# A change to a kernel

A Trainium2 kernel in raw Bass. Each change is traced through the code before it is run; then its result is given, and at the end why.

## The inputs

From the reference program:

~~~python
D_MODEL = 1024
BATCH = 1
SEQ = 256
DEPTH = 2
CTX_LEN = 256
GRID_W = 64
N_HEADS = 16
HEAD_DIM = D_MODEL // N_HEADS
D_FF = 2816
N_MIXERS = 2
NA_KH_MAX = 8
NA_KW = 16
NA_QC = 16
NA_KBW = 2 * NA_KW
CONV_W = 3
ROPE_BASE = 10000.0
N_MOD = 9
N_NA_LAYERS = (DEPTH + N_MIXERS - 1) // N_MIXERS
N_CONV_LAYERS = DEPTH // N_MIXERS
DN_ALPHA = (2.0 * DEPTH) ** 0.25
DN_BETA = (8.0 * DEPTH) ** -0.25
LN_EPS = 1e-6
N_META = 16
CHUNK = 128
PAD = CHUNK
ROPE_THETA = 10000.0
EPS = 1e-6
LB_FLOOR = 1e-30
RET_HEADS = 4
RET_DK = 128
RET_DV = 256
HG_HEADS = 8
HG_DK = 128
HG_DV = 128
DA_HEADS = 8
DA_DH = 64
DA_DV = 2 * DA_DH
N_BRANCH = 3
BRANCH_WIDTH = 1024
Q_BLOCK = 128
MASK_VALUE = -1e30
RET_QK_W = RET_HEADS * RET_DK
RET_V_W = RET_HEADS * RET_DV
HG_K_W = HG_HEADS * HG_DK
HG_V_W = HG_HEADS * HG_DV
DA_QK_W = DA_HEADS * 2 * DA_DH
DA_V_W = DA_HEADS * DA_DV
IN_WIDTH = sum(IN_SPLITS)
F32 = jnp.float32
_drawn_inputs = setup_inputs
def setup_inputs(seed=0):
    out = dict(first_inputs(seed))
    for name, value in second_inputs(seed + 1).items():
        if name != "x":
            out[name + "_2"] = value
    return out
def setup_inputs(seed=0):
    import zlib
    import numpy as np
    out = dict(_drawn_inputs(seed))
    spreads = {}
    factors = {'na_rpb': 26.951,
     'hg_lb_2': 13.119,
     'da_subln_g_2': 4.827,
     'norm_ffn_g_2': 2.842,
     'ffn_conv_b_2': 5.51,
     'norm_final_g_2': 8.114}
    for name, (base, spread) in spreads.items():
        noise = np.random.default_rng([zlib.crc32(name.encode()), seed]).standard_normal(out[name].shape)
        drawn = base * np.exp(spread * noise) if base else spread * noise
        out[name] = jnp.asarray(drawn.astype(out[name].dtype))
    for name, factor in factors.items():
        out[name] = (out[name] * factor).astype(out[name].dtype)
    return out
~~~

## The kernel

This version passes the check below. Parts that the changes do not touch are left out, as marked.

~~~python
from contextlib import ExitStack
import math
import numpy as np
import concourse.bass as bass
from concourse import mybir
F32 = mybir.dt.float32
F32R = mybir.dt.float32r
I32 = mybir.dt.int32
ALU = mybir.AluOpType
ACT = mybir.ActivationFunctionType
AX = mybir.AxisListType
P = 128
# ... lines 13 to 16 left out
SEQ = 256
# ... lines 18 to 20 left out
T2 = N_META + SEQ
# ... lines 22 to 29 left out
FIRST_PLACE = (0, 2, 1, 3)
# ... lines 31 to 33 left out
GRID_W, GRID_H = 64, SEQ // 64
RH = 4
HH = 8
DH = 8
# ... lines 38 to 116 left out
def gemm_steps(w):
    steps = []
    def add(name, units, src, layer=0, t0=0, T=SEQ, kch=SHALLOW, unroll=False):
        steps.append(dict(name=name, units=units, src=src, layer=layer, t0=t0, T=T, kch=kch, unroll=unroll))
    def plain(ap, col0=0):
        v = ap.rearrange("(k p) n -> p k n", p=P)
        def src(u, k0, nk):
# ... lines 124 to 127 left out
    def paired(ap, first, second):
        v = ap.rearrange("(k p) n -> p k n", p=P)
        def src(u, k0, nk):
# ... lines 131 to 133 left out
    for layer in range(DEPTH):
        for r in range(3):
            T = T1 if (layer, r) == (0, 0) else SEQ
            if r != 1:
                half = 0 if r == 0 else 1
# ... lines 139 to 155 left out
    for layer in range(DEPTH):
# ... lines 157 to 183 left out
    U, S = 0, 0
# ... lines 185 to 196 left out
RPB_W = 128
def two_block_kernel(nc, w, tokens, meta, cols_d, const1_d, const2_d, rpb_d, rpb_skew, out_d):
    steps, n_chunks = gemm_steps(w)
    ctx = ExitStack()
    with ctx:
# ... lines 202 to 214 left out
        R = Region(base)
# ... lines 216 to 223 left out
        ones = R.take("ones", [P, P])
# ... lines 225 to 231 left out
        A = Region(common_end)
# ... lines 233 to 261 left out
        NQ = A4.take("NQ", [P, KT, SEQ])
# ... lines 263 to 273 left out
        UP = A5.take("UP", [P, KT, SEQ + 2])
        CV = A5.take("CV", [P, KT, SEQ])
        A5.at = max(A5.at, e1_end)
        con2 = Region(arena // 32 * 32 - 4 * NC2 - 32).take("con2", [P, NC2])
        B = Region(common_end)
# ... lines 279 to 290 left out
        EX = B.take("EX", [P, KT, T2])
        MI = B.take("MI", [P, 24, T2])
        MJ = B.take("MJ", [P, 8, T2])
# ... lines 294 to 309 left out
        PS = ctx.enter_context(nc.psum_tensor("PS", [P, 8, PW], F32))
# ... lines 311 to 320 left out
        s_chunk = sem("chunks_multiplied")
        s_ada = sem("ada_parts_multiplied")
        s_free = sem("units_evacuated")
        s_act = sem("act_epilogue")
# ... lines 325 to 354 left out
        for s in steps:
            s["act0"], s["mid0"], s["hid0"], s["gb0"], s["part0"] = act, mid, hid, gb, parts
            s["wide"] = s["name"] in ("glu", "res") and s["T"] == SEQ
# ... lines 358 to 364 left out
        def gate_sums(p):
            return GU[:, 2 * p:2 * p + 2, SEQ:2 * SEQ]
# ... lines 367 to 376 left out
        def behind(eng, s, split, epilogue, second=None, between=None, after=None, ahead_of=None):
            def two(i, first=False):
                for p in range(2):
                    u = 2 * i + p
                    *early, (S_last, slot_last, nk_last, more) = ahead(s, i, p)
                    for S, slot, nk, wanted in early:
# ... lines 383 to 423 left out
        def sm(name, c=0):
            names = ("ag", "ag_", "gate", "gate_", "xg", "xb", "ab", "ab_", "lbm0", "lbm1", "olb0", "olb1",
                     "sub", "lam", "t0", "t1", "t2", "t3")
            at = names.index(name + "_" * c) * KT
            return small[:, at:at + KT]
        def smcol(name, n, c=0, w=1):
            names = ("ag", "ag_", "gate", "gate_", "xg", "xb", "ab", "ab_", "lbm0", "lbm1", "olb0", "olb1",
                     "sub", "lam", "t0", "t1", "t2", "t3")
            return small[:, bass.ds(names.index(name + "_" * c) * KT + n, w)]
        turns_done, pairs_done = [0], [0]
        SUM_BANK, VAR_BANK, COL_BANK, ROW_BANK = 4, 5, 5, 6
        def bank(p, j, n=1):
            return PS[:, 2 * p + j:2 * p + j + n, :]
        def ones_pair(b, src, T, v):
            for k in (2 * v, 2 * v + 1):
                last = nc.tensor.matmul(PS[:, b, 0:T], ones[:], src[:, k, 0:T], start=(k == 0), stop=(k == KT - 1))
            return last
        def keep_busy(pe, n, bank=2):
            for _ in range(n):
                nc.tensor.matmul(PS[:, bank, 0:2 * P].rearrange("p (a t) -> p a t", a=2), ones[:], bc(ident, 2),
# ... lines 444 to 446 left out
        def ones_sum(dst, src, n):
            for k in range(n):
                last = nc.tensor.matmul(dst, ones[:], src[:, k, :], start=(k == 0), stop=(k == n - 1))
# ... lines 450 to 458 left out
        def gate_room(s, n):
            if s["name"] == "gate" and s["tile"] == 16:
                return MI[:, bass.ds(16 + n, 2), :]
# ... lines 462 to 493 left out
        s_dx = sem("da_masked_and_max")
# ... lines 495 to 515 left out
        s_osq = sem("head_squared")
        s_filled = sem("first_gate_tile_multiplied")
        s_fill = sem("gate_logits_copied")
        s_oms = sem("head_square_sum")
        s_oln = sem("head_log")
# ... lines 521 to 545 left out
        def half_first(layer, n):
            return 6 * layer + 2 * n
# ... lines 548 to 553 left out
        def head_rdev(n, half):
            if n == 0:
                return MJ[:, 2 * half:2 * half + 2, :]
            return (MJ[:, 0:8, :] if n == 1 else MI[:, 16:24, :])[:, 4 * half:4 * half + 4, :]
        def pair_rdev(n, v):
            if n == 0:
                return bc(MJ[:, v, :], 2)
            return (MJ[:, 0:8, :] if n == 1 else MI[:, 16:24, :])[:, 2 * v:2 * v + 2, :]
        def tail_logs(act, layer, n, half):
            rs = head_rdev(n, half)
            bias, scale = epsc[:, 0:1], 1.0 / (256 if n == 0 else 128)
            if n < 2:
                act.wait_ge(s_oms, oms_first(layer, n) + 2 * half + 2)
                b, w_ = ((2, 0)[half], 2) if n == 0 else (4 * half, 4)
# ... lines 568 to 577 stand in the diff
            act.wait_ge(s_oln, half_first(layer, n) + (2 if n == 2 else half + 1))
            rs = head_rdev(n, half)
            nc.scalar.activation(rs, rs, ACT.Exp, scale=-0.5).then_inc(s_ord, 1)
        def tail_high(act, layer, n, v):
            act.wait_ge(s_ot, pair_first(layer, n) + v + 1)
            nc.scalar.copy(OH[:, 2 * v:2 * v + 2, :], EX[:, 2 * v:2 * v + 2, :]).then_inc(s_oth, 1)
        def tail_scale(dve, layer, n, v):
            dve.wait_ge(s_ord, half_first(layer, n) + v // 2 + 1)
            y = EX[:, 2 * v:2 * v + 2, :]
# ... lines 587 to 591 left out
        def tail_low(dve, layer, n, v):
            dve.wait_ge(s_oth, pair_first(layer, n) + v + 1)
            t = slice(2 * v, 2 * v + 2)
            nc.vector.tensor_tensor(OL[:, t, :], EX[:, t, :], OH[:, t, :].bitcast(F32),
                                    ALU.subtract).then_inc(s_tail_low, 1)
        def values_pe(pe, s, n):
            t0, wd = CHUNKS[n]
            src = (MI[:, 8:16, :], MJ, MI[:, 16:24, :])[s["values"]]
# ... lines 600 to 603 left out
            for f in range(KT):
                last = nc.tensor.transpose(PS[0:wd, 4 + f // 4, (f % 4) * P:(f % 4 + 1) * P],
                                           src[:, f, t0:t0 + wd], ident)
            last.then_inc(s_vt, 1)
        def values_act(act, s, n):
            t0, wd = CHUNKS[n]
            act.wait_ge(s_vt, 3 * (3 * s["layer"] + s["values"]) + n + 1)
            nc.scalar.copy(VT[0:wd, n, :].rearrange("p (a t) -> p a t", a=2), PS[0:wd, 4:6, :]).then_inc(s_vc, 1)
        def rope_first(s):
            return 24 * s["layer"] + (8 if s["at"] == 7168 else 0)
        def rope_pe(pe, s, tiles, freed):
# ... lines 615 to 617 left out
            for u in tiles:
                if first + u >= 2:
                    pe.wait_ge(s_rope1, first + u - 1)
                nc.tensor.matmul(PS[:, 6 + u % 2, 0:T2], rot, MI[:, u, :], start=True, stop=True).then_inc(s_rot, 1)
        def rope_dve(dve, s, tiles):
            first = rope_first(s)
            sin = cc("sin_d" if s["at"] == 7168 else "sin_r")
            for u in tiles:
# ... lines 626 to 628 left out
                nc.vector.tensor_tensor(EX[:, u % 2, :], PS[:, 6 + u % 2, 0:T2], sin,
                                        ALU.mult).then_inc(s_rope1, 1)
            for u in tiles:
                dve.wait_ge(s_rope1, first + u + 1)
                dve.wait_ge(s_ropec, first + u + 1)
                nc.vector.tensor_tensor(MI[:, u, :], MI[:, u, :], EX[:, u % 2, :], ALU.add).then_inc(s_rope2, 1)
        def rope_pool(pool, s, n):
            first = rope_first(s)
            cos = cc("cos_d" if s["at"] == 7168 else "cos_r")
            for u in range(n):
                pool.wait_ge(s_rot, first + u + 1)
                nc.gpsimd.tensor_tensor(MI[:, u, :], MI[:, u, :], cos, ALU.mult).then_inc(s_ropec, 1)
        def ret_pe(pe, layer, U_end, early):
            pe.wait_ge(s_free, U_end + 2)
            u0, hh0 = 3 * RH * layer, tail_first(layer, 0)
            pe.wait_ge(s_rope2, 24 * layer + 8)
            pe.wait_ge(s_vc, 3 * (3 * layer + 1))
            for u in range(3 * RH):
                h, n = divmod(u, 3)
                t0, wd = CHUNKS[n]
                if u >= 4:
                    pe.wait_ge(s_rd, u0 + u - 3)
                nc.tensor.matmul(PS[0:wd, ret_bank(u), 0:T2 - t0], MI[:, 4 + h, t0:t0 + wd], MI[:, h, t0:T2],
                                 start=True, stop=True).then_inc(s_rs, 1)
            def square_sum(h):
                pe.wait_ge(s_osq, hh0 + h + 1)
                ones_sum(PS[:, (2, 3, 0, 1)[h], 0:T2], MI[:, 8 + 2 * h:10 + 2 * h, :], 2).then_inc(s_oms, 1)
            for h in range(RH):
                pe.wait_ge(s_rd, u0 + 3 * (h if h < 2 else RH - 1) + 3)
# ... lines 658 to 665 left out
            early(0)
            square_sum(RH - 1)
            early(1)
            early(2)
            early(3)
            pe.wait_ge(s_oln, half_first(layer, 0) + 2)
# ... lines 672 to 675 left out
        def ret_act(act, layer, early_split, early_gate):
            for h in range(RH):
                act.wait_ge(s_oev, evac_first(layer, 0) + h + 1)
                b = ret_out_bank(h)
                nc.scalar.activation(MI[:, 8 + 2 * h:10 + 2 * h, :], PS[:, b:b + 2, 0:T2],
                                     ACT.Square).then_inc(s_osq, 1)
            tail_logs(act, layer, 0, 0)
            early_split(0)
            tail_logs(act, layer, 0, 1)
            tail_exps(act, layer, 0, 0)
            tail_exps(act, layer, 0, 1)
            early_split(1)
            early_gate(0)
            tail_high(act, layer, 0, 0)
            early_split(2)
            tail_high(act, layer, 0, 1)
            tail_high(act, layer, 0, 2)
            early_gate(1)
            tail_high(act, layer, 0, 3)
            early_split(3)
# ... lines 696 to 700 left out
        def ret_dve(dve, link, layer, early_split, early_gate):
            u0 = 3 * RH * layer
            dve.wait_ge(s_dec, RH * (layer + 1))
            for h in range(RH):
                for n, (t0, wd) in enumerate(CHUNKS):
                    dve.wait_ge(s_rs, u0 + 3 * h + n + 1)
# ... lines 707 to 710 left out
            hh0 = tail_first(layer, 0)
            for h in range(RH):
                dve.wait_ge(s_o, hh0 + h + 1)
                b = ret_out_bank(h)
                nc.vector.tensor_tensor(EX[:, 2 * h:2 * h + 2, :], PS[:, b:b + 2, 0:T2],
                                        MI[:, 16 + 2 * h:18 + 2 * h, :], ALU.mult).then_inc(s_oev, 1)
            early_split(0)
            tail_scale(dve, layer, 0, 0)
            tail_scale(dve, layer, 0, 1)
            early_split(1)
            early_gate(0)
            tail_scale(dve, layer, 0, 2)
            tail_low(dve, layer, 0, 0)
            early_split(2)
            tail_scale(dve, layer, 0, 3)
            tail_low(dve, layer, 0, 1)
            tail_low(dve, layer, 0, 2)
            early_gate(1)
            tail_low(dve, layer, 0, 3)
# ... lines 730 to 735 stand in the diff
        def lambda_act(act, layer):
            act.wait_ge(s_lams, layer + 1)
            nc.scalar.activation(sm("t1")[:, 0:2], PS[:, 6, 0:2], ACT.Exp).then_inc(s_lame, 1)
        def lambda_products(layer):
            lp = COLS["lam"] + 4 * layer
# ... lines 741 to 750 left out
        def da_bank(h):
            return 5 + 2 * (h % 2)
        def da_weights(u):
            return flat(MG[:, 2 + 2 * (u % 2):4 + 2 * (u % 2), :])
        def da_pe(pe, s, U_end, early):
            layer = s["layer"]
            pe.wait_ge(s_free, U_end + 2)
            u0, hh0 = DU * layer, tail_first(layer, 2)
            rope_pe(pe, s, (14, 15), U_end + 2)
            pe.wait_ge(s_vc, 3 * (3 * layer + 3))
            def scores(u):
                h, n = DA[u]
                b, w_ = 2 * (u % 2), da_width(u)
                if u >= 2:
                    pe.wait_ge(s_dx, u0 + u - 1)
                pe.wait_ge(s_rope2, 24 * layer + 17 + (h if n < 2 else 4 * h + 3))
                if n < 2:
                    for m in range(2):
                        r = slice(64 * m, 64 * m + 64)
                        last = nc.tensor.matmul(PS[:, b + m, 0:w_], MI[r, h, n * P:(n + 1) * P], MI[r, 8 + h, 0:w_],
                                                start=True, stop=True)
                else:
                    for x in range(4):
                        for m in range(2):
                            r = slice(64 * m, 64 * m + 64)
                            last = nc.tensor.matmul(PS[32 * x:32 * x + 32, b + m, 0:T2],
                                                    MI[r, 4 * h + x, T2 - 32:T2], MI[r, 8 + 4 * h + x, :],
                                                    start=True, stop=True)
                last.then_inc(s_ds, 1)
            def outs(u):
                h, n = DA[u]
                pe.wait_ge(s_dc, u0 + u + 1)
                if n == 0 and h >= 2:
                    pe.wait_ge(s_osq, hh0 + h - 1)
# ... lines 785 to 787 left out
                for c in range(n + 1):
                    last = nc.tensor.matmul(PS[:, da_bank(h), n * P:(n + 1) * P], VT[:, c, f],
# ... lines 790 to 793 left out
                for c, (k0, kw) in enumerate(CHUNKS):
                    at = c * P + 32 * (h % 4) + 16
                    last = nc.tensor.matmul(PS[:, da_bank(h), SEQ:T2], VT[0:kw, c, f], RS[0:kw, h // 4, at:at + 16],
                                            start=(c == 0), stop=(c == 2))
                last.then_inc(s_o, 1)
            def transposes(u):
                pe.wait_ge(s_dw, u0 + u + 1)
                if u:
                    pe.wait_ge(s_dc, u0 + u)
                for c in range(DA[u][1] + 1):
# ... lines 804 to 809 stand in the diff
                if t >= 6 and DA[t - 6][1] < 2:
# ... lines 811 to 827 stand in the diff
            def weights_free(u):
                x = u - 2 if DA[u - 2][1] < 2 else u - 4
                if x >= 0 and DA[x][1] < 2:
                    h, n = DA[x]
                    if n:
                        act.wait_ge(s_o, hh0 + h + 1)
                    else:
                        act.wait_ge(s_dp, DH * layer + h + 1)
            for t in range(DU + 7):
                if 5 <= t < DU + 5:
                    u = t - 5
                    h, n = DA[u]
                    act.wait_ge(s_dt, u0 + u + 1)
                    if n < 2:
                        weights_free(u)
                        nc.scalar.copy(da_weights(u)[:, 0:(n + 1) * P], PS[:, 4, 0:(n + 1) * P]).then_inc(s_dc, 1)
                    else:
                        nc.scalar.copy(RS[:, h, 0:2 * P], PS[:, 4, 0:2 * P])
                        nc.scalar.copy(RS[0:N_META, h, 2 * P:3 * P],
                                       PS[0:N_META, 4, 2 * P:3 * P]).then_inc(s_dc, 1)
                if 2 <= t < DU + 2:
                    u = t - 2
                    act.wait_ge(s_dx, u0 + u + 1)
                    for m in range(2):
                        e = MJ[:, 2 * (u % 4) + m, 0:da_width(u)]
                        last = nc.scalar.activation(e, e, ACT.Exp, bias=dst[:, u % 4, m:m + 1], scale=-1.0,
                                                    accum_out=dst[:, u % 4, 2 + m:3 + m])
                    last.then_inc(s_de, 1)
# ... lines 856 to 887 stand in the diff
                    w_ = da_width(u)
                    dve.wait_ge(s_de, u0 + u + 1)
                    st = dst[:, u % 4, :]
                    link(nc.vector.reciprocal(st[:, 2:4], st[:, 2:4]))
                    if u >= 2:
                        dve.wait_ge(s_dt, u0 + u - 1)
# ... lines 894 to 898 left out
                if 1 <= t <= DU:
                    u = t - 1
                    n, w_ = DA[u][1], da_width(u)
                    dve.wait_ge(s_ds, u0 + u + 1)
                    if u >= 4:
                        dve.wait_ge(s_dw, u0 + u - 3)
                    mask = con2[:, C2["dmask"] + n * T2:C2["dmask"] + n * T2 + w_]
                    for m in range(2):
                        last = nc.vector.tensor_tensor_reduce(MJ[:, 2 * (u % 4) + m, 0:w_],
                                                              PS[:, 2 * (u % 2) + m, 0:w_], mask,
# ... lines 909 to 918 stand in the diff
            for v in range(4):
                tail_low(dve, layer, 2, v)
                if v < 2:
                    tail_scale(dve, layer, 2, v + 2)
        NL = len(LEVELS)
        Q_, CBT, K_ = MI[:, 0:8, :], MI[:, 8:16, :], MI[:, 16:24, :]
# ... lines 925 to 970 left out
        def hg_pe(pe, layer, U_end, early):
# ... lines 972 to 976 left out
            early(0)
            for n in range(NL):
                if n == 1:
                    early(1)
# ... lines 981 to 984 left out
            early(2)
            pe.wait_ge(s_hk, NPICK * (layer + 1))
            pe.wait_ge(s_ha, a + HA_LEVEL + NL + 2)
            for n in range(2):
                for h in range(HH):
                    last = nc.tensor.transpose(PS[:, 2 * n + h // 4, (h % 4) * P:(h % 4 + 1) * P],
                                               EX[:, h, n * P:(n + 1) * P], ident)
# ... lines 992 to 999 left out
            early(3)
            pe.wait_ge(s_hd, d + HDV)
            pe.wait_ge(s_hp, p + HPO)
            u0 = tail_first(layer, 1)
# ... lines 1004 to 1016 left out
            def square_sums(v):
                pe.wait_ge(s_osq, u0 + v + 1)
                for x in range(2):
                    last = nc.tensor.matmul(PS[:, hg_out_bank(v) + x, 0:T2], ones[:], QB[:, 2 * v + x, :],
                                            start=True, stop=True)
                last.then_inc(s_oms, 1)
# ... lines 1023 to 1029 left out
            pe.wait_ge(s_oln, half_first(layer, 1) + 1)
# ... lines 1031 to 1037 left out
        def hg_logs(act, layer):
            act.wait_ge(s_hf, 4 * (layer + 1))
            nc.scalar.activation(EX[:], EX[:], ACT.Ln)
# ... lines 1041 to 1044 left out
        def level_exps(act, layer, n):
            act.wait_ge(s_hr, NL * layer + n + 1)
            act.wait_ge(s_hp, HPO * layer + 2 + n)
            x = (EX, MJ)[n % 2]
# ... lines 1049 to 1057 left out
        def hg_act(act, layer, early_split, early_gate, early_logits):
# ... lines 1059 to 1067 left out
            nc.scalar.activation(EX[:, :, 0:2 * P], EX[:, :, 0:2 * P], ACT.Exp).then_inc(s_ha, 1)
            for n in range(2):
                act.wait_ge(s_ht, t + LEVEL_PE + n + 1)
                nc.scalar.copy(KDT[:, n, :].rearrange("p (a t) -> p a t", a=2),
                               PS[:, 2 * n:2 * n + 2, :]).then_inc(s_ha, 1)
            early_split(0)
            early_gate(0)
            early_gate(1)
            early_split(1)
            for v in range(4):
                act.wait_ge(s_oev, evac_first(layer, 1) + v + 1)
                b = hg_out_bank(v)
                nc.scalar.activation(QB[:, 2 * v:2 * v + 2, :], PS[:, b:b + 2, 0:T2], ACT.Square).then_inc(s_osq, 1)
            tail_logs(act, layer, 1, 0)
            early_split(2)
            tail_logs(act, layer, 1, 1)
            tail_exps(act, layer, 1, 0)
            tail_exps(act, layer, 1, 1)
            early_split(3)
# ... lines 1087 to 1092 left out
        def left_exponents(pool, layer, n):
# ... lines 1094 to 1099 left out
            left, _, _ = halves((EX, MJ)[n % 2][:], LEVELS[n])
# ... lines 1101 to 1128 left out
        def hg_gates(dve, link, layer, n):
# ... lines 1130 to 1139 left out
            link(nc.vector.tensor_scalar(EX[:, n:n + 2, :], f, 2.0 ** -60, None, ALU.max))
            nc.vector.tensor_scalar(f, f, 2.0 ** 60, 1.0, ALU.mult, ALU.min).then_inc(s_hf, 1)
        def hg_cumulate(dve, link, layer):
            dve.wait_ge(s_ha, HAC * layer + 1)
            link(nc.vector.tensor_tensor(CBT, CBT, EX[:], ALU.add))
# ... lines 1145 to 1156 left out
        def right_exponents(dve, layer, n):
# ... lines 1158 to 1163 left out
            _, er, _ = halves((EX, MJ)[n % 2][:], LEVELS[n])
            _, cr, ref = halves(CBT, LEVELS[n])
            nc.vector.tensor_tensor(er, cr, ref, ALU.subtract).then_inc(s_hr, 1)
        def level_operands(dve, layer, n):
            s = LEVELS[n]
            el, er, _ = halves((EX, MJ)[n % 2][:], s)
# ... lines 1170 to 1178 left out
        def hg_dve(dve, link, layer, early_split, early_gate):
# ... lines 1180 to 1194 left out
            def pick_level(n, c):
# ... lines 1196 to 1202 left out
                for t0, wd, src in parts:
                    src = src.rearrange("p a (h t) -> p (a h) t", t=wd)
                    mask = con2[0:wd, m:m + wd].bitcast(I32)
                    last = nc.vector.copy_predicated(right_half(AM[0:wd, :, t0:t0 + wd], s),
                                                     bc(right_half(mask, s), HH), right_half(src, s))
                last.then_inc(s_hk, 1)
            def end_exponents():
                c2 = CBT[:, :, 0:2 * P].rearrange("p h (c t) -> p h c t", c=2)
                ref = bass.AP(c2.tensor, c2.offset + P - 1, [c2.ap[0], [T2, KT], [P, 2], [0, P]])
                e2 = EX[:, :, 0:2 * P].rearrange("p h (c t) -> p h c t", c=2)
# ... lines 1213 to 1237 left out
            early_split(0)
# ... lines 1239 to 1241 left out
            u0 = tail_first(layer, 1)
            for v in range(4):
                dve.wait_ge(s_o, u0 + v + 1)
# ... lines 1245 to 1281 left out
        def na_values_act(act, h):
            n, a = divmod(h, 2)
            act.wait_ge(s_nvt, h + 1)
            nc.scalar.copy(NV[:, n, a * PW:(a + 1) * PW], PS[:, SUM_BANK, :]).then_inc(s_nvc, 1)
# ... lines 1286 to 1353 left out
        def na_act(act):
            for t in range(NU + 9):
# ... lines 1356 to 1359 left out
                if 5 <= t < NU + 5:
                    u = t - 5
                    if u % 4 != 1:
# ... lines 1363 to 1365 left out
                        nc.scalar.copy(PT[:, u % 4, :], PS[:, 2 + u % 2, :]).then_inc(s_nc, 1)
# ... lines 1367 to 1371 left out
                if t >= 12 and t % 4 == 0:
                    hp = (t - 12) // 4
                    act.wait_ge(s_no, 2 * hp + 2)
                    nc.scalar.copy(XH[:, hp, 0:SEQ], PS[:, 6 + hp % 2, 0:SEQ]).then_inc(s_no_high, 1)
        def na_dve(dve, link):
            for t in range(NU + 9):
# ... lines 1378 to 1399 left out
                if t < NU:
# ... lines 1401 to 1405 left out
                    b = TBZ[:, at:at + SEQ]
                    b = bass.AP(b.tensor, b.offset, [b.ap[0], [NH * 6 * GRID_W - at, 2], [1, SEQ]])
# ... lines 1408 to 1415 left out
        def na_low(dve, hp):
            dve.wait_ge(s_no_high, hp + 1)
            nc.vector.tensor_tensor(XL[:, hp, 0:SEQ], PS[:, 6 + hp % 2, 0:SEQ], XH[:, hp, 0:SEQ].bitcast(F32),
                                    ALU.subtract).then_inc(s_no_low, 1)
        def na_pool(pool):
            cos = bc(con1[:, C1["cos"]:C1["cos"] + SEQ], 2)
# ... lines 1422 to 1430 left out
        def rms_pe_pair(pe, m, v):
            if m and v == 3:
                pe.wait_ge(s_sqacc, 5 * m)
                nc.tensor.matmul(PS[:, VAR_BANK, 0:T2], ones[:], rms_squares(m)[:, 0, :], start=True, stop=False)
# ... lines 1435 to 1443 left out
        def rms_act(act, m):
# ... lines 1445 to 1449 left out
            if m < 4:
                for k in range(0, KT, 2):
                    act.wait_ge(s_rmod, KT * m + k + 2)
                    nc.scalar.copy(NHh[:, k:k + 2, :], TN[:, k:k + 2, :]).then_inc(s_rxh, 1)
# ... lines 1454 to 1467 left out
        def _(sp):
# ... lines 1469 to 1472 left out
            def load(dst, loaded, parts):
                for src, ks, ns in parts:
                    sp.dma_start(dst[:, ks, ns], src).then_inc(loaded, 16)
            def load_ada(dst, loaded, n, c):
                for x, src in enumerate(ada_src(n, c)):
                    d = dst[:, 2 * x:2 * x + 2, :].rearrange("p a n -> p (a n)")
                    sp.dma_start(d, src).then_inc(loaded, 16)
# ... lines 1480 to 1490 left out
            def load_unit(s, u, p, S0):
                for c, (k0, nk) in enumerate(s["kch"]):
# ... lines 1493 to 1495 left out
                    if not isinstance(S, int) or S:
                        load(raw[:, slot], s_raw[slot], s["src"](u, k0, nk))
                    for A in issued_after(S):
                        load_part(A)
            for n in (0, 2, 1, 3):
                if n == 1:
                    load(raw[:, 0], s_raw[0], steps[0]["src"](0, *SHALLOW[0]))
# ... lines 1503 to 1517 left out
        def _(pe):
# ... lines 1519 to 1521 left out
            def ada_part(n, c):
                t, x = divmod(n, TURN)
                if n < ADA_FIRST:
                    src = raw0[:, 4 * FIRST_PLACE[n] + c]
# ... lines 1526 to 1528 left out
                else:
                    A = 4 * (n - ADA_FIRST) + c
                    src = parts_at[part_slot[A]]
# ... lines 1532 to 1535 left out
                for y in range(2):
                    k = 2 * c + y
                    h, g = divmod(k, 4)
                    last = nc.tensor.matmul(PS[32 * g:32 * g + 32, rows, :],
                                            SCW[:, k, SC0 - 2 * x:SC0 - 2 * x + 32],
                                            src[:, 2 * y:2 * y + 2, :].rearrange("p a n -> p (a n)"),
# ... lines 1542 to 1584 left out
            def early_piece(s, i):
# ... lines 1586 to 1589 left out
                if c == 0 and f:
                    pe.wait_ge(s_fill, 4 * s["layer"] + f)
# ... lines 1592 to 1602 left out
            for n_step, s in enumerate(steps):
# ... lines 1604 to 1630 left out
                        pe.wait_ge(s_hl, s["hid0"] + 2 * c)
                def gemm_unit(u, p, S, slot0):
                    kch = s["kch"]
                    for c, (k0, nk) in enumerate(kch):
                        pe.wait_ge(s_low, S + c + 5)
                        rows_ready(u, c, k0 + nk)
# ... lines 1637 to 1643 stand in the diff
                                ada_columns(0)
                            out = bank(p, j)[:, :, t0:T].rearrange("p a n -> p (a n)")
                            for k in range(nk):
                                wh = high[:, slot, k, j * P:(j + 1) * P]
                                wl = low[:, slot, k, j * P:(j + 1) * P]
                                xh, xl = mh[:, k0 + k, t0:T], ml[:, k0 + k, t0:T]
# ... lines 1650 to 1670 left out
                def sum_pair(v):
                    pe.wait_ge(s_acc, 5 * (norms + 1))
                    nc.tensor.matmul(PS[:, SUM_BANK, 0:T], ones[:], row_acc(T), start=True, stop=False)
# ... lines 1674 to 1680 left out
                else:
                    if s.get("norm") and norms == 0:
                        pe.wait_ge(s_ones, 1)
                    for u in range(s.get("begun", 0), s["units"]):
                        gemm_unit(u, u % 2, s["S0"] + nch * u, slot_of(s, u % 2, 0))
                        if s["U0"] + u - 1 in turn_unit:
                            ada_columns(turn_unit.index(s["U0"] + u - 1))
# ... lines 1688 to 1715 left out
                if s.get("rms"):
                    pe.wait_ge(s_free, U_end + 2)
                    keep_busy(pe, 2)
                    rms_pe_pair(pe, rmss, 3)
                    rmss += 1
                    if rmss < 5:
                        keep_busy(pe, 5)
                        pe.wait_ge(s_rrd, rmss)
                        keep_busy(pe, 5)
                if name == "mgate" and s["n"] == 2:
                    keep_busy(pe, 7, 6)
                if name == "branch" and s["n"] == 2:
                    keep_busy(pe, 7, 6)
                if name == "q":
                    na_pe(pe, U_end)
                if "mixer" in s:
                    (ret_pe, hg_pe, da_pe)[s["mixer"]](pe, s if s["mixer"] == 2 else s["layer"], U_end,
                                                       lambda x: (early_piece if s["mixer"] == 2 else early_chunk)(
                                                           steps[n_step + 1], x))
        @block.scalar
        def _(act):
            norms = rmss = 0
            def split_high(S, slot, nk):
                act.wait_ge(s_raw[slot], 8 * (S - slot) + 32)
                act.wait_ge(s_chunk, S + 1)
                nc.scalar.copy(high[:, slot, 0:nk, :], raw[:, slot, 0:nk, :]).then_inc(s_high, 1)
            def split_x_high(m, pairs=range(0, KT, 2)):
                for k in pairs:
                    act.wait_ge(s_modd, KT * m + k + 2)
                    T = T1 if m < 2 else SEQ
                    nc.scalar.copy(XH[:, k:k + 2, 0:T], TQ[:, k:k + 2, 0:T]).then_inc(s_xh, 1)
# ... lines 1747 to 1763 left out
            def early_sigmoid(u, s):
                if s["n"] == 2:
                    act.wait_ge(s_fill, 4 * s["layer"] + 2 * u + 2)
                    room = merge_room(2, u)
                    nc.scalar.activation(room, room, ACT.Sigmoid).then_inc(s_act, 1)
                    return
                if s["n"] == 1 and u == 0:
                    room = merge_room(1, 0)
                    act.wait_ge(s_logits, s["layer"] + 1)
                    nc.scalar.activation(room, room, ACT.Sigmoid).then_inc(s_act, 1)
# ... lines 1774 to 1776 left out
                nc.scalar.activation(merge_room(s["n"], u), PS[:, b:b + 2, 0:T2], ACT.Sigmoid).then_inc(s_act, 1)
            def early_logits(s):
                b = early_bank(1, 0)
                act.wait_ge(s_chunk, s["S0"] + 6)
                nc.scalar.copy(merge_room(1, 0), PS[:, b:b + 2, 0:T2]).then_inc(s_logits, 1)
            for n_step, s in enumerate(steps):
                name, T = s["name"], s["T"]
                def epilogue(u, p):
                    U = s["U0"] + u
                    done = s["S0"] + len(s["kch"]) * (u + 1) + 4
                    if name == "glu" and wide(s, u):
                        act.wait_ge(s_chunk, done)
                        ps = bank(p, 0, 2).rearrange("p a (x n) -> p a x n", x=2)
                        nc.scalar.copy(gate_sums(p), ps[:, :, 1, :]).then_inc(s_act, 1)
                    elif name == "glu":
                        act.wait_ge(s_hl, s["hid0"] + u + 1)
                        act.wait_ge(s_chunk, done)
                        nc.scalar.activation(SG[:, p:p + 1, 0:T], bank(p, 0)[:, :, 0:T],
                                             ACT.Sigmoid).then_inc(s_act, 1)
                    elif name == "cgate":
                        act.wait_ge(s_chunk, done)
                        act.wait_ge(s_free, U + 1)
                        nc.scalar.copy(SG[:, p:p + 1, 0:T], bank(p, 0)[:, :, 0:T]).then_inc(s_act, 1)
                    elif name in ("gate", "mgate"):
                        act.wait_ge(s_chunk, done)
                        room = merge_room(s["n"], u) if name == "mgate" else gate_room(s, 2 * u)
                        nc.scalar.activation(room, bank(p, 0, 2)[:, :, 0:T],
                                             ACT.Sigmoid).then_inc(s_act, 1)
                    elif name == "forget":
                        act.wait_ge(s_chunk, done)
                        ps = bank(p, 0, 2)[:, :, 0:T]
                        nc.scalar.activation(MI[:, bass.ds(8 + 2 * u, 2), :], ps, ACT.Sigmoid).then_inc(s_act, 1)
                        nc.scalar.activation(MI[:, bass.ds(16 + 2 * u, 2), :], ps, ACT.Sigmoid,
                                             scale=-1.0).then_inc(s_act, 1)
                    elif name == "conv":
# ... lines 1812 to 1814 left out
                        for j in range(2):
                            ft = FT * j + u
                            nc.scalar.activation(CB[:, 2 * p + j:2 * p + j + 1, :], bank(p, j)[:, :, 0:T], ACT.Identity,
                                                 bias=col("conv_b", s["layer"] * 2 * FT + ft),
                                                 scale=col("conv_w", (3 * s["layer"] + 2) * 2 * FT + ft)
                                                 ).then_inc(s_act, 1)
                def conv_high(u, p):
                    act.wait_ge(s_gb, s["gb0"] + u + 1)
                    nc.scalar.copy(G2H[:, bass.ds(u, 1), :], SG2[:, 2 + p:3 + p, :]).then_inc(s_hh, 1)
                def second(u, p):
                    U = s["U0"] + u
                    if name == "glu":
                        act.wait_ge(s_free, U + 3)
                        if wide(s, u):
                            act.wait_ge(s_hl, s["hid0"] + u + 1)
                            nc.scalar.activation(SG[:, p:p + 1, 0:T], gate_sums(p)[:, 0:1, :],
                                                 ACT.Sigmoid).then_inc(s_act, 1)
                            act.wait_ge(s_mid, s["mid0"] + 2 * u + 2)
                        nc.scalar.copy(GH[:, bass.ds(u, 1), 0:T], SG[:, p:p + 1, 0:T]).then_inc(s_hh, 1)
                    elif name == "bgate":
                        act.wait_ge(s_free, U + 3)
                        nc.scalar.copy(GH[:, bass.ds(2 * u, 2), 0:T],
                                       SG[:, p, :].rearrange("p (a t) -> p a t", a=2)).then_inc(s_hh, 1)
                    elif name == "conv":
                        act.wait_ge(s_free, U + 3)
                        nc.scalar.activation(SG2[:, p:p + 1, :], CB[:, 2 * p:2 * p + 1, :],
                                             ACT.Sigmoid).then_inc(s_act, 1)
# ... lines 1842 to 1846 left out
                if rows_due is not None:
                    def between(m=rows_due):
                        residual_rows(m, SEQ)
# ... lines 1850 to 1869 left out
                    level_exps(act, s["layer"], 0)
# ... lines 1871 to 1908 left out
                if name == "branch" and s["n"] == 2:
                    for hf in range(2):
                        k = slice(4 * hf, 4 * hf + 4)
                        act.wait_ge(s_yadd, 8 * s["layer"] + 2 * hf + 6)
                        nc.scalar.copy(NHh[:, k, :], Y[:, k, :]).then_inc(s_yh, 1)
        @block.vector
        def _(dve):
# ... lines 1916 to 1946 left out
            def modulated(hf, src, T):
                for k in range(4 * hf, 4 * hf + 4):
                    for c in range(T // SEQ):
                        t = slice(c * SEQ, (c + 1) * SEQ)
                        last = nc.vector.tensor_scalar(TQ[:, k, t], src[:, k, t], sm("ag", c)[:, k:k + 1],
# ... lines 1952 to 1958 left out
            def modulate(m, src, T, before):
                for hf in range(2):
                    before(hf)
                    modulated(hf, src, T)
# ... lines 1963 to 1975 left out
            def ada_turns(U):
                if U in turn_unit:
                    ada_rows(turn_unit.index(U))
                if U - 1 in turn_unit:
                    ada_modulation(turn_unit.index(U - 1))
# ... lines 1981 to 1992 left out
            nc.vector.memset(ones[:], 1.0).then_inc(s_ones, 1)
# ... lines 1994 to 2014 left out
            first_columns(1)
            modulated(1, X, T1)
            x_low(0, 1, T1)
            for S in range(2, NSLOT):
                split_low(S, S, 4)
# ... lines 2020 to 2026 stand in the diff
                name, T = s["name"], s["T"]
                if name == "cgate":
                    nc.vector.memset(UP[:, :, 0:SEQ + 2:SEQ + 1], 0.0)
                def epilogue(u, p):
                    U = s["U0"] + u
                    done = s["S0"] + len(s["kch"]) * (u + 1) + 4
                    if name == "glu" and wide(s, u):
                        sums = gate_sums(p)
                        dve.wait_ge(s_act, s["act0"] + 2 * u + 1)
# ... lines 2036 to 2038 left out
                    elif name == "res":
# ... lines 2040 to 2050 left out
                        for j in range(2):
                            for c in range(T // SEQ):
                                t = slice(c * SEQ, (c + 1) * SEQ)
# ... lines 2054 to 2066 left out
                    elif name == "cgate":
                        f = bass.ds(u, 1)
                        dve.wait_ge(s_act, s["act0"] + u + 1)
                        nc.vector.tensor_tensor(UP[:, f, 1:SEQ + 1], SG[:, p:p + 1, 0:T],
                                                bank(p, 1)[:, :, 0:T], ALU.mult).then_inc(s_free, 1)
                        dve.wait_ge(s_free, U + 3)
                        for tap in range(3):
                            w_tap = col("sc_w", tap * KT + u)
                            x = UP[:, f, tap:tap + SEQ]
# ... lines 2076 to 2088 left out
                    elif name == "store":
                        dve.wait_ge(s_chunk, done)
                        dst = MJ[:, bass.ds(2 * u, 2), :] if s["tile"] == 24 else MI[:, bass.ds(s["tile"] + 2 * u, 2), :]
                        nc.vector.tensor_copy(dst, bank(p, 0, 2)[:, :, 0:T]).then_inc(s_free, 1)
                    elif name == "gate":
                        dve.wait_ge(s_act, s["act0"] + u + 1)
                        d = gate_room(s, 2 * u)
                        nc.vector.tensor_tensor(d, d, bank(p, 0, 2)[:, :, 0:T], ALU.mult).then_inc(s_free, 1)
                    elif name in ("forget", "mgate"):
                        n = 2 if name == "forget" else 1
                        dve.wait_ge(s_act, s["act0"] + n * (u + 1))
# ... lines 2100 to 2118 left out
                    elif name == "conv":
                        for j in range(2):
                            ft = FT * j + u
                            ps = bank(p, j)
                            dve.wait_ge(s_act, s["act0"] + 3 * u + j + 1)
# ... lines 2124 to 2134 left out
                def second(u, p):
                    if name == "glu" and wide(s, u):
                        sg, sums = SG[:, p:p + 1, 0:T], gate_sums(p)
                        dve.wait_ge(s_act, s["act0"] + 2 * u + 2)
# ... lines 2139 to 2141 left out
                    elif name == "conv":
                        dve.wait_ge(s_act, s["act0"] + 3 * u + 3)
# ... lines 2144 to 2149 left out
                def glu_hidden(u, p):
                    sg = SG[:, p:p + 1, 0:T]
                    dve.wait_ge(s_act, s["act0"] + u + 1)
# ... lines 2153 to 2230 left out
        def _(pool):
# ... lines 2232 to 2274 left out
            for s in steps:
# ... lines 2276 to 2290 left out
                if s["name"] == "res" and s["layer"] == 0 and s["r"] == 0:
# ... lines 2292 to 2294 left out
                    for j in range(6):
                        pool.wait_ge(s_free, U_end + 3 + j // 2)
                        for rp in range(2):
                            src = bass.AP(rpb_skew.tensor, (1 - rp + j) * RPB_W + GRID_W - 1,
                                          [[NH * 7 * RPB_W - 1, GRID_W], [7 * RPB_W, NH], [1, GRID_W]])
                            pool.dma_start(TB[64 * rp:64 * rp + 64, :, j, :], src).then_inc(s_bias, 16)
# ... lines 2301 to 2316 left out
def kernel(**inputs):
# ... lines 2318 to 2340 left out
    out = nc.dram_tensor("out_dram", (P, KT, SEQ), F32, kind="ExternalOutput").ap()
# ... lines 2342 to 2345 left out
    return np.ascontiguousarray(got.transpose(2, 1, 0).reshape(1, SEQ, D))
~~~

## The check

Each version is built for the chip and then run in the instruction-level simulator with its race detector on. The run must end, and the outputs must be finite and agree with the reference within bounds. A version can fail by a data race, a semaphore race, a deadlock, NaN or inf, wrong values, a read of memory that it has not written, or a refusal by the build. The simulator fills memory that was never written with NaN and refuses most reads of bytes that still belong to an earlier tile.

## Change 1, to the kernel above

~~~diff
--- before.py
+++ after.py
@@ -568,10 +568,10 @@
                 nc.scalar.activation(rs, PS[:, b:b + w_, 0:T2], ACT.Ln, bias=bias, scale=scale).then_inc(s_oln, 1)
                 return
             act.wait_ge(s_oms, oms_first(layer, 2) + (2, 5)[half])
-            src = PS[:, 4 + 2 * half:6 + 2 * half, :].rearrange("p b (h t) -> p (b h) t", h=2)
+            src = PS[:, 2 + 2 * half:4 + 2 * half, :].rearrange("p b (h t) -> p (b h) t", h=2)
             last = nc.scalar.activation(rs[:, :, 0:SEQ], src, ACT.Ln, bias=bias, scale=scale)
             if half:
-                last = nc.scalar.activation(MI[:, 16:24, SEQ:T2], PS[:, 3, 0:P].rearrange("p (h t) -> p h t", h=DH),
+                last = nc.scalar.activation(MI[:, 16:24, SEQ:T2], PS[:, 6, 3 * P:4 * P].rearrange("p (h t) -> p h t", h=DH),
                                             ACT.Ln, bias=bias, scale=scale)
             last.then_inc(s_oln, 1)
         def tail_exps(act, layer, n, half):
@@ -730,6 +730,9 @@
             early_split(3)
         DA = [(g, 2) if x < 0 else (4 * g + x // 2, x % 2) for g in range(2) for x in range(-1, DH)]
         DU = len(DA)
+        DA_PIECES = (1, 2, 6, 9, 13, 16, 19, 22)
+        DA_FILLS = (4, 11, 17, 24)
+        DA_SPLITS = (12, 14, 21, 24)
         def lambda_pe(pe, layer):
             pe.wait_ge(s_lamp, layer + 1)
             nc.tensor.matmul(PS[:, 6, 0:2], ones[:], sm("t0")[:, 0:2], start=True, stop=True).then_inc(s_lams, 1)
@@ -804,6 +807,10 @@
                     k0, kw = CHUNKS[c]
                     last = nc.tensor.transpose(PS[0:kw, 4, c * P:(c + 1) * P], MG[:, u % 2, k0:k0 + kw], ident)
                 last.then_inc(s_dt, 1)
+            def head_sums(x):
+                pe.wait_ge(s_osq, hh0 + 2 * x + 2)
+                nc.tensor.matmul(PS[:, 2 + x, :].rearrange("p (h t) -> p h t", h=2), ones[:],
+                                 MI[:, 16 + 2 * x:18 + 2 * x, 0:SEQ], start=True, stop=True).then_inc(s_oms, 1)
             for t in range(DU + 6):
                 if t < DU:
                     scores(t)
@@ -811,17 +818,17 @@
                     outs(t - 6)
                 if 4 <= t < DU + 4:
                     transposes(t - 4)
-                if 2 <= t < 18 and t % 2 == 0:
-                    if t == 2:
+                if t in DA_PIECES:
+                    if t == DA_PIECES[0]:
                         pe.wait_ge(s_rope1, 24 * layer + 24)
-                    early((t - 2) // 2)
+                    early(DA_PIECES.index(t))
+                if t in (20, 21):
+                    pe.wait_ge(s_dx, u0 + DU)
+                    head_sums(t - 20)
             pe.wait_ge(s_dc, u0 + DU)
-            pe.wait_ge(s_fill, 4 * (layer + 1))
-            for x in range(4):
-                pe.wait_ge(s_osq, hh0 + (7 if x < 2 else 8))
-                nc.tensor.matmul(PS[:, 4 + x, :].rearrange("p (h t) -> p h t", h=2), ones[:],
-                                 MI[:, 16 + 2 * x:18 + 2 * x, 0:SEQ], start=True, stop=True).then_inc(s_oms, 1)
-            nc.tensor.matmul(PS[:, 3, 0:P].rearrange("p (h t) -> p h t", h=DH), ones[:], MI[:, 16:24, SEQ:T2],
+            head_sums(2)
+            head_sums(3)
+            nc.tensor.matmul(PS[:, 6, 3 * P:4 * P].rearrange("p (h t) -> p h t", h=DH), ones[:], MI[:, 16:24, SEQ:T2],
                              start=True, stop=True).then_inc(s_oms, 1)
         def da_act(act, layer, early_split, early_gate):
             u0, hh0 = DU * layer, tail_first(layer, 2)
@@ -856,32 +863,36 @@
                 if t >= 7 and DA[t - 7][1] == 1:
                     h = DA[t - 7][0]
                     act.wait_ge(s_o, hh0 + h + 1)
-                    nc.scalar.copy(EX[:, h, :], PS[:, da_bank(h), 0:T2])
+                    if h < DH - 1:
+                        nc.scalar.copy(EX[:, h, :], PS[:, da_bank(h), 0:T2])
                     nc.scalar.activation(MI[:, 16 + h, :], PS[:, da_bank(h), 0:T2], ACT.Square).then_inc(s_osq, 1)
-                if t in (5, 9, 13, 17):
-                    x = (t - 5) // 4
+                    if h == DH - 1:
+                        nc.scalar.copy(EX[:, h, :], PS[:, da_bank(h), 0:T2])
+                if t == 22:
+                    tail_logs(act, layer, 2, 0)
+                if t in DA_FILLS:
+                    x = DA_FILLS.index(t)
                     if x % 2:
                         act.wait_ge(s_chunk, merge_step(layer, 2)["S0"] + x + 5)
                     else:
                         act.wait_ge(s_filled, 2 * layer + x // 2 + 1)
                     nc.scalar.copy(GR[:, x, :], PS[:, 6, 0:T2]).then_inc(s_fill, 1)
-                if 18 <= t < 22:
-                    early_split(t - 18)
-            early_gate(0)
-            early_gate(1)
-            for half in range(2):
-                tail_logs(act, layer, 2, half)
+                if t in DA_SPLITS:
+                    early_split(DA_SPLITS.index(t))
+            tail_logs(act, layer, 2, 1)
             for half in range(2):
                 tail_exps(act, layer, 2, half)
             for v in range(4):
                 tail_high(act, layer, 2, v)
+            early_gate(0)
+            early_gate(1)
         def merge_step(layer, n):
             return next(s for s in steps if s["name"] == "mgate" and s["layer"] == layer and s["n"] == n)
         def da_dve(dve, link, s, early_split, early_gate):
             layer = s["layer"]
             u0 = DU * layer
             for t in range(DU + 4):
-                if t == 4:
+                if t == 0:
                     rope_dve(dve, s, (14, 15))
                 if 3 <= t < DU + 3:
                     u = t - 3
@@ -909,10 +920,10 @@
                                                               -(64 ** -0.5), -NEG, ALU.add, ALU.min,
                                                               dst[:, u % 4, m:m + 1])
                     last.then_inc(s_dx, 1)
-                if t >= 19:
-                    early_split(t - 19)
+                if t in DA_SPLITS:
+                    early_split(DA_SPLITS.index(t))
+            early_gate(0)
             early_split(3)
-            early_gate(0)
             early_gate(1)
             tail_scale(dve, layer, 2, 0)
             tail_scale(dve, layer, 2, 1)
@@ -1637,7 +1648,7 @@
                         if c == 0:
                             pe.wait_ge(s_free, s["U0"] + u + 1)
                             if name == "mgate" and s["n"] == 2 and u == 3:
-                                pe.wait_ge(s_oln, half_first(s["layer"], 2) + 2)
+                                pe.wait_ge(s_oln, half_first(s["layer"], 2) + 1)
                         slot = (slot0 + c) % NSLOT
                         for j in range(2):
                             if isinstance(S, int) and S + c == 0 and j == 1:
@@ -2020,7 +2031,10 @@
             def early_low(x, s):
                 split_low(s["S0"] + NSLOT + x, x, 4)
             def early_free(u, s):
-                dve.wait_ge(s_act, s["act0"] + u + 1)
+                if s["n"] == 2:
+                    dve.wait_ge(s_fill, 4 * s["layer"] + 2 * u + 2)
+                else:
+                    dve.wait_ge(s_act, s["act0"] + u + 1)
                 dve.wait_ge(s_free, s["U0"] + u + 2)
                 dve.sem_inc(s_free, 1)
             for n_step, s in enumerate(steps):
~~~

### Trace

1. Hunks in order.
- `tail_logs` n=2: Ln sources move from banks 4-7 to 2-5; the meta source moves from `PS[:, 3, 0:P]` to `PS[:, 6, 3*P:4*P]`.
- New constants `DA_PIECES`, `DA_FILLS`, `DA_SPLITS`.
- `head_sums(x)`: waits `s_osq` hh0+2x+2, reads MI 16+2x..17+2x, writes bank 2+x, increments `s_oms`.
- `da_pe` loop: early pieces retimed; head sums 0 and 1 at t=20, 21; `s_fill` 4*(layer+1) wait removed; meta sum goes to bank 6.
- `da_act`: for h=7 the EX copy follows the Square; `tail_logs` half 0 at t=22; fills and splits retimed; `early_gate` moved last.
- `da_dve`: rope at t=0; splits at `DA_SPLITS`; `early_gate(0)` before the retained `early_split(3)`.
- `gemm_unit`: `s_oln` wait for mgate 2, u=3 drops from +2 to +1.
- `early_free`: n=2 waits `s_fill` instead of `s_act`.

2. Index table. DU=18. DA[0]=(0,2), DA[1..8]=heads 0-3, DA[9]=(1,2), DA[10..17]=heads 4-7. Head h has its n=1 unit at u=2,4,6,8,11,13,15,17. PE runs `outs(u)` at t=u+6; ACT squares at t=u+7, so at t=9,11,13,15,18,20,22,24. Loop ranges: PE 0..23, ACT 0..24, DVE 0..21.

3. Split counts. Is `early_split(3)` doubled on DVE? `range(DU + 4)` ends at 21, so t=12,14,21 give splits 0,1,2, t=24 never occurs, and the call after the loop gives 3. ACT reaches t=24 and gives all four. Each engine makes four.

4. Splits against pieces. `split_high(S0+NSLOT+x)` waits `s_chunk` S+1. In the numbering where chunk c done is c+5 (`done = S0 + kch*(u+1) + 4`), and with slot x for x in 0..3, that means chunk S0+x finished. Odd fills wait `S0 + x + 5` with x=1,3. Old timing: fill x at ACT t=5+4x follows pieces 2x, 2x+1 at PE t=2+4x, 4+4x. So fill x needs piece 2x+1, and chunk S0+1 ends with piece 3, chunk S0+3 with piece 7. The body of `early_piece` is left out. The latest possible completions: chunks 0,1 by piece 3 (PE t=9), chunks 2,3 by piece 7 (t=22), chunk 2 possibly at piece 5 (t=16) or 6 (t=19).
- ACT splits 0,1 at t=12,14 follow PE t=9.
- Split 3 at ACT t=24 needs PE t=22, which needs `s_dc` from ACT t≤22 and `s_osq` from ACT t≤18. Both come earlier.
- Split 2 at ACT t=21: could it need piece 7? PE t=22 runs `outs(16)`, waiting `s_dc` u0+17, given at ACT t=21 by the copy at the top of that trip, before the split. PE t=21 needs `s_osq` hh0+4 (ACT t=15) and `transposes(17)` needs `s_dc` u0+17 and `s_dw` u0+18 (DVE t=20, before its split at t=21). Even the late case has no cycle.

5. Fills. Fill 0 at ACT t=4 needs piece 1 at PE t=2; piece 0 at PE t=1 waits `s_rope1` 24*layer+24. DVE now does the rope at t=0, needing only `rope_pe`, issued before the PE loop, and `s_ropec` from Pool after `s_rot`. Fill 1 (ACT 11) needs piece 3 (PE 9); fill 2 (ACT 17) piece 5 (PE 16); fill 3 (ACT 24) piece 7 (PE 22). PE t=16 needs `s_dc` u0+12, from ACT t=16, ahead of fill 2. In the other direction `pe.wait_ge(s_fill, 4*layer + f)` gates pieces 2, 4, 6 at PE t=6, 13, 19, after ACT t=4, 11, 17; ACT t=17 needs `transposes(12)` at PE t=16. Every edge points backward in time.

6. Head sums 0 and 1. Banks 2,3 hold the scores of odd u; the last reader is DVE for u=17, whose `s_dx` increment reaches u0+18. `pe.wait_ge(s_dx, u0 + DU)` closes that. DVE does it at t=18, needing `s_dw` of its own t=16. MI tiles 16..19 are squared by ACT t≤15, covered by `s_osq` hh0+2 and hh0+4.

7. `tail_logs` half 0 at ACT t=22. It waits `s_oms` +2 (PE t=21), reads banks 2,3, and writes MI 16:20 columns 0:SEQ, which sums 0,1 have finished reading. The meta sum reads only SEQ:T2 of these tiles. `bank(1, 0, 2)` is banks 2,3, rewritten by mgate u=3; `s_oln` +1 is exactly this Ln, so the lowered wait suffices.

8. Head sum 2 into bank 4. Last reader: the ACT copy for u=17, closed by `pe.wait_ge(s_dc, u0 + DU)`. It waits `s_osq` hh0+6.

9. Head sum 3 into bank 5. `da_bank(h)` is 5 for even h; head 6 uses it. Its copy and Square at ACT t=22 precede the Square of head 7, and `s_osq` hh0+8 covers them. For h=7 the copy reads bank 7 after the increment; the old code wrote sum 3 into bank 7, the new code writes no sum there. Readers of EX tile 7 wait `s_ord`, incremented later on ACT by `tail_exps`. The next writer of bank 7 is a later step, behind further ACT signals.

10. Meta sum into bank 6. Bank 6 is also the staging bank of the pieces: `nc.scalar.copy(GR[:, x, :], PS[:, 6, 0:T2])`. Is fill 3 ordered against the new matmul? ACT trip t=24 runs, in order: Square of head 7 with `.then_inc(s_osq, 1)` reaching hh0+8, the EX copy, then fill 3 reading bank 6 columns 0:272. PE after the loop waits `s_dc`, `s_osq` hh0+6, `s_osq` hh0+8, then issues the matmul into bank 6 columns 384:512 with no further wait. The line `pe.wait_ge(s_fill, 4 * (layer + 1))` is removed, and the piece waits reach only 4*layer+3. Fill 3 comes after the increment PE waits on, so nothing orders PE's write against ACT's read.

11. Consequence. The columns are disjoint, so no byte is shared. Both accesses cover all 128 partitions of bank 6. The Trainium skill, "PSUM — Partial Sum Buffer", states that a TensorE write and a ScalarE read on one bank and quadrant collide even on disjoint columns, with wrong data for the reader. The timing is close: PE runs a 512-column sum and then the meta sum while ACT runs one short copy and then fill 3. `start=True` clears only bits, so without a collision the fill data stays intact.

12. Remaining places. The meta Ln waits `s_oms` +5, the fifth increment, and reads exactly the written columns. `early_free` now frees on `s_fill` +2, +4: DVE `early_gate(1)` needs ACT t=24, which needs no DVE work placed after it; split 3 on DVE follows `split_high` at ACT t=24. The sigmoids now come after `tail_high(3)`, which waits `s_ot` from `tail_scale(3)`, which waits only `s_ord`. The consumers of the sigmoid rooms are left out. `s_act` order is kept, since epilogues u=2,3 follow on ACT.

13. Weighing. No deadlock or count mismatch appears. One fault stands on every schedule as an ordering gap: the meta matmul and fill 3 share bank 6 unordered. A detector working on bytes alone would let it through, which leaves real room for a pass; bank conflicts count as races, so the forecast is a data race on PSUM bank 6.

Verdict before the run: it fails with a data race (chance of passing: 36 in 100).

### Result

The version failed with a data race.

~~~text
PsumBankConflict: PSUM bank conflict (core 0): PE WRITE(PS) and the earlier Activation READ(PS) both use PSUM bank 6, partitions 0-31, and nothing orders them: the earlier instruction is Activation instruction #1065 and engine PE is only synchronized with Activation instructions through #1063.
Prior Instruction I-20279 : ACT TensorCopy wait:S[chunks_multiplied]>=456 out=[dt.float32@GR_110_set+816:[[2176, 128], [1, 272]]] in=[dt.float32@PS_set+3072:[[4096, 128], [1, 272]]]  update:S[gate_logits_copied]++1
Current Instruction I-11939 :  PE Matmult out=[dt.float32@PS_set+3456:[[4096, 128], [1, 128]]] in=[dt.float32@MI_102_set+4608:[[6528, 128], [272, 8], [1, 16]], dt.float32@ones_55_set:[[128, 128], [1, 128]]] start_tensor_calc=True stop_tensor_calc=True tile_size=(128, 128) tile_position=(0, 0)  update:S[head_square_sum]++1
~~~

## Trying a fix

Step 10 found this: ACT #1065, the `gate_logits_copied` read of bank 6, is unordered against PE's `head_square_sum` write at +3456, synchronized only through #1063. Restore the full `s_fill` wait before the meta sum. `keep_busy(pe, 7, 6)` likewise needs `s_oln` +2, since `gemm_unit` now waits +1.

~~~diff
--- before.py
+++ after.py
@@ -829,4 +829,5 @@
             head_sums(2)
             head_sums(3)
+            pe.wait_ge(s_fill, 4 * (layer + 1))
             nc.tensor.matmul(PS[:, 6, 3 * P:4 * P].rearrange("p (h t) -> p h t", h=DH), ones[:], MI[:, 16:24, SEQ:T2],
                              start=True, stop=True).then_inc(s_oms, 1)
@@ -1735,4 +1736,5 @@
                         keep_busy(pe, 5)
                 if name == "mgate" and s["n"] == 2:
+                    pe.wait_ge(s_oln, half_first(s["layer"], 2) + 2)
                     keep_busy(pe, 7, 6)
                 if name == "branch" and s["n"] == 2:
~~~

Fill 3 must finish before the meta sum, and its own piece is already issued at t=22, so no cycle arises. The second wait orders the meta Ln's read of bank 6 before the filler matmuls; that Ln needs only the fifth `s_oms`, issued earlier. Both counts come from ACT alone. What remains is a second fault in left-out consumers of the sigmoids or in retimed pieces, which makes a pass likely but not certain. Chance of passing: 80 in 100.

The patched version passed the check.

The pass confirms that the `s_fill` wait orders the last fill before the meta sum. It cures the fault and gives up only their overlap; all four head sums keep their new places, ahead of that wait. That piece 7 completes the fill's chunk is inferred from left-out lines. The `s_oln` wait before `keep_busy(pe, 7, 6)` mends the second printed place, but no run tested it alone. The patched version was not run on a chip.

## Why change 1 failed

The deciding rule is per bank and quadrant, as the Trainium skill, "PSUM — Partial Sum Buffer", states: disjoint columns do not separate a TensorE write from a ScalarE read. By that page a chip is harmed when the two overlap in time, with a collision error and wrong data for the reader. Before the change all four head sums, the one into bank 6 included, stood behind `pe.wait_ge(s_fill, 4 * (layer + 1))`, and the meta sum used bank 3.

The trace in hindsight. Steps 10 and 11 decided it, and the result settles step 13's doubt: the detector reports a bank conflict on disjoint columns. Step 4 misstates one bound: at PE t=22 `outs(16)` is head 7 with n=0, so it waits `s_osq` hh0+6, which ACT gives at t=20, not t≤18; the conclusion stands, since t=20 is still before t=24. Step 7's "the lowered wait suffices" holds for banks 2 and 3 only: `keep_busy(pe, 7, 6)` after this mgate writes bank 6, which the meta Ln now reads, and in the printed lines of the failing version no wait takes over from the old +2. The trace missed this; the patched version adds that wait, and the failing run, stopped earlier, does not test it. Steps 4 and 5 inferred which piece completes each chunk and fill from the old timing, with `early_piece` largely left out; step 10's "reach only 4*layer+3" rests on the same partial body. Step 9's "next writer of bank 7 is a later step" and step 12's sigmoid consumers rested on left-out lines; the patched version's pass shows no fault there.

To carry over. When a change moves a matmul output into another PSUM bank or removes a wait, list every other engine's access to that bank in the quadrants that the matmul writes, disjoint columns included. Check that each earlier one is ordered before the matmul, for instance by coming, on its own engine, no later than the compute instruction whose increment some wait ahead of the matmul counts, and that the next write to the bank that is to come after the result's reader is ordered after that reader.
